# A change to a kernel

A Trainium2 kernel in raw Bass. Each change is traced through the code before it is run; then its result is given, and at the end why.

## The inputs

From the reference program:

~~~python
D_MODEL = 1024
BATCH = 1
SEQ = 1024
DEPTH = 2
DEC_BATCH = 1
DEC_SEQ = 32
PAST_LEN = 256
CHUNK = 64
N_MIXERS = 2
N_HEADS = 16
HEAD_DIM = D_MODEL // N_HEADS
PAST_CHUNKS = 8
REACH = PAST_CHUNKS * CHUNK
BAND = (PAST_CHUNKS + 1) * CHUNK
MAX_REL = 128
N_REL = 2 * MAX_REL + 1
MLP_BLOCK = 128
GMLP_WIDTH = D_MODEL
N_GROUPS = 16
GROUP_DIM = GMLP_WIDTH // N_GROUPS
D_FF = 2816
CONV_W = 3
N_A = (DEPTH + 1) // 2
N_B = DEPTH // 2
EPS = 1e-6
NEG = -1e30
kernel_name = "hybrid_chunk_band_attn_gmlp_convffn_step"
_drawn_inputs = setup_inputs
def setup_inputs(seed: int = 0) -> dict:
    key = jax.random.key(seed)
    ks = jax.random.split(key, 24)
    nrm = lambda k, shp, s: jax.random.normal(k, shp, jnp.float32) * s
    ca = min(REACH, PAST_LEN)
    return {
        "x_prompt": nrm(ks[0], (BATCH, SEQ, D_MODEL), 1.0),
        "x_sample": nrm(ks[1], (DEC_BATCH, DEC_SEQ, D_MODEL), 1.0),
        "cache_a_k": nrm(ks[2], (N_A, DEC_BATCH, ca, N_HEADS, HEAD_DIM), 1.0),
        "cache_a_v": nrm(ks[3], (N_A, DEC_BATCH, ca, N_HEADS, HEAD_DIM), 1.0),
        "state_ffn_conv": nrm(ks[4], (DEPTH, DEC_BATCH, CONV_W - 1, 2 * D_FF), 1.0),
        "ln_mix": 1.0 + nrm(ks[5], (DEPTH, D_MODEL), 0.05),
        "ln_ffn": 1.0 + nrm(ks[6], (DEPTH, D_MODEL), 0.05),
        "ln_final": 1.0 + nrm(ks[7], (D_MODEL,), 0.05),
        "a_w_qkv": nrm(ks[8], (N_A, D_MODEL, 3 * D_MODEL), D_MODEL ** -0.5),
        "a_rel_bias": nrm(ks[9], (N_A, N_HEADS, N_REL), 0.5),
        "a_w_o": nrm(ks[10], (N_A, D_MODEL, D_MODEL), D_MODEL ** -0.5),
        "b_w_in": nrm(ks[11], (N_B, D_MODEL, 2 * GMLP_WIDTH), D_MODEL ** -0.5),
        "b_v_norm": 1.0 + nrm(ks[12], (N_B, GMLP_WIDTH), 0.05),
        "b_w_s": nrm(ks[13], (N_B, N_GROUPS, MLP_BLOCK, MLP_BLOCK), MLP_BLOCK ** -0.5),
        "b_bias_s": 1.0 + nrm(ks[14], (N_B, N_GROUPS, MLP_BLOCK), 0.1),
        "b_w_out": nrm(ks[15], (N_B, GMLP_WIDTH, D_MODEL), GMLP_WIDTH ** -0.5),
        "f_w_up": nrm(ks[16], (DEPTH, D_MODEL, 2 * D_FF), D_MODEL ** -0.5),
        "f_conv_w": nrm(ks[17], (DEPTH, CONV_W, 2 * D_FF), CONV_W ** -0.5),
        "f_conv_b": nrm(ks[18], (DEPTH, 2 * D_FF), 0.02),
        "f_w_down": nrm(ks[19], (DEPTH, D_FF, D_MODEL), D_FF ** -0.5),
    }
def setup_inputs(seed=0):
    import zlib
    import numpy as np
    out = dict(_drawn_inputs(seed))
    spreads = {}
    factors = {'f_conv_b': 2.792}
    for name, (base, spread) in spreads.items():
        noise = np.random.default_rng([zlib.crc32(name.encode()), seed]).standard_normal(out[name].shape)
        drawn = base * np.exp(spread * noise) if base else spread * noise
        out[name] = __import__('jax').numpy.asarray(drawn.astype(out[name].dtype))
    for name, factor in factors.items():
        out[name] = (out[name] * factor).astype(out[name].dtype)
    return out
~~~

## The kernel

This version passes the check below. Parts that the changes do not touch are left out, as marked.

~~~python
from contextlib import ExitStack
import concourse.bass as bass
from concourse import mybir
F32 = mybir.dt.float32
F32R = mybir.dt.float32r
ALU = mybir.AluOpType
ACT = mybir.ActivationFunctionType
AX = mybir.AxisListType
P = 128
BANK = 512
EPS = 1e-6
NEG = -1e30
def build(nc, x_prompt, x_sample, cache_a_k, cache_a_v, state_ffn_conv, ln_mix, ln_ffn, ln_final,
# ... lines 14 to 17 left out
    SEQ, D = x_prompt.shape[1:]
    DEC = x_sample.shape[1]
    DEPTH = ln_mix.shape[0]
    HEADS, HD = cache_a_k.shape[3:]
    PAST = cache_a_k.shape[2]
    NREL = a_rel_bias.shape[2]
# ... lines 24 to 29 left out
    TW = SEQ + DEC
    SMP = SEQ
    AW = TW + 2 * GAP
    CH = [(0, 352), (352, 352), (704, TW - 704)]
    NCH = len(CH)
    CONV_N = [352, 352, TW + GAP - 704]
    NB = SEQ // P
    BLOCKS = [(P * b, P) for b in range(NB)] + [(SMP, DEC)]
    CK = 64
    VAR = 3 * CK
    REV = 2 * P + CK
    PAIRS = HEADS * HD // P
    FT = FF // P
    FIT = FT // 2
    CT = 2 * FT
    SCALE = HD ** -0.5
    QSCALE = 1.0 / SCALE
    assert HD == CK and FT % 2 == 0 and KEEP == 512 and PAST == 2 * P and MB == P
    ctx = ExitStack()
    def sem(name):
        return ctx.enter_context(nc.semaphore(name))
    def hold(name, shape, dt=F32):
        return ctx.enter_context(nc.sbuf_tensor(name, shape, dt))
    x = hold("x", [P, KT, TW])
    gx_hi = hold("gx_hi", [P, KT, TW], F32R)
    gx_lo = hold("gx_lo", [P, KT, TW], F32R)
    rstd = hold("rstd", [P, TW])
    ident = hold("ident", [P, P])
    ones = hold("ones", [P, P])
    gains = hold("gains", [P, 5 * KT])
    taps = [hold(f"taps{i}", [P, 6, CT]) for i in range(DEPTH)]
    raw0 = hold("raw0", [P, 2048])
# ... lines 62 to 85 stand in the diff
        ("raw1", [P, 2048], F32), ("w_hi2", [P, 1024], F32R), ("w_hi3", [P, 1024], F32R),
        ("w_lo2", [P, 1024], F32R), ("w_lo3", [P, 1024], F32R),
        ("a_gate", [P, AW], F32), ("a_val", [P, AW], F32), ("s_gate", [P, TW + GAP], F32),
        ("h_hiA", [P, TW], F32R), ("h_hiB", [P, TW], F32R), ("h_gap", [P, -2 * TW % 256], F32), ("h_loA", [P, TW], F32R), ("h_loB", [P, TW], F32R),
# ... lines 90 to 92 left out
    final_g, y2 = region(("final_g", [P, D], F32), ("y2", [P, D], F32))
    y_tile = [raw0[:, :D], raw0[:, D:], y2[:, :]]
    vT, ws_raw, v_n, wsT, bs, gain_v, gm_t, rc_v = region(
        ("vT", [P, KT, TW], F32), ("ws_raw", [P, GROUPS, P], F32), ("v_n", [P, 2, D], F32),
        ("wsT", [P, GROUPS, P], F32), ("bs", [P, KT, P], F32), ("gain_v", [P, D], F32),
        ("gm_t", [P, 2, 352], F32), ("rc_v", [P, NB + 1], F32))
    f_hi, f_lo = w_hi + [w_hi2, w_hi3], w_lo + [w_lo2, w_lo3]
    bias_scratch = nc.dram_tensor("bias_scratch", [HEADS, CK, REV], F32, kind="Internal").ap()
    o_scratch = nc.dram_tensor("o_scratch", [2, PAIRS - 1, P, TW], F32R, kind="Internal").ap()
# ... lines 102 to 107 left out
    def chunk(t, c):
        start, n = CH[c]
        return t[..., start:start + n]
# ... lines 111 to 114 left out
    def linear(pe, out, hi, lo, c, norm=None, tiles=range(KT), stop=True, gated=False):
        for k in tiles:
            if norm is not None:
                pe.wait_ge(Norm.lo, norm.tiles + KT * c + k + 1)
# ... lines 119 to 121 left out
            last = product(pe, out, (hi[:, cut], lo[:, cut]), (chunk(gx_hi[:, k, :], c), chunk(gx_lo[:, k, :], c)),
# ... lines 123 to 128 left out
    class Norm:
        def __init__(self, index, which, x_ready, split=True):
            self.which, self.x_ready, self.split = which, x_ready, split
            self.tiles, self.sums, self.nth = KT * NCH * index, KT * NCH * (index - 1), index - 2
        hi = sem("norm_hi")
        lo = sem("norm_lo")
# ... lines 135 to 150 left out
        def act_square(self, act, c, d):
            k = KT * c + d
            at_least(act, self.added, self.sums + k - 1)
            act.activation(squares[:, k % 2, :CH[c][1]], chunk(x[:, d, :], c), ACT.Square).then_inc(self.squared, 1)
        def act_hi(self, act, c, d):
            act.activation(chunk(gx_hi[:, d, :], c), chunk(x[:, d, :], c), ACT.Copy, scale=self.gain(d))\
                .then_inc(self.hi, 1)
        def dve_tile(self, dve, c, d):
            if self.split:
                dve.wait_ge(self.hi, self.tiles + KT * c + d + 1)
                dve.scalar_tensor_tensor(chunk(gx_lo[:, d, :], c), chunk(x[:, d, :], c), self.gain(d),
                                         chunk(gx_hi[:, d, :], c), ALU.mult, ALU.subtract).then_inc(self.lo, 1)
        def pool(self, pool, c):
            for d in range(KT):
# ... lines 165 to 167 left out
                if d == 0:
                    pool.tensor_copy(chunk(total, c), sq).then_inc(self.added, 1)
                else:
                    pool.wait_ge(self.added, self.sums + k)
                    pool.tensor_tensor(chunk(total, c), chunk(total, c), sq, ALU.add).then_inc(self.added, 1)
        def dve_sums(self, dve, c):
            for d in range(KT):
# ... lines 175 to 178 left out
                if d == 0:
                    dve.tensor_copy(chunk(total, c), sq).then_inc(self.added, 1)
                else:
                    dve.tensor_tensor(chunk(total, c), chunk(total, c), sq, ALU.add).then_inc(self.added, 1)
        COLS = ((slice(0, P), slice(0, NB)), (slice(0, DEC), slice(NB, NB + 1)))
        SPREAD = ((0, SEQ // 2, P, 6), (SEQ // 2, SEQ, P, 7), (SMP, TW, DEC, 6))
# ... lines 185 to 190 left out
        def dve_columns(self, dve):
# ... lines 192 to 196 left out
            for k, (rows, cut) in enumerate(self.COLS):
                dve.wait_ge(self.c_root, 2 * self.nth + k + 1)
                dve.reciprocal(rs_col[rows, cut], rs_col[rows, cut]).then_inc(self.c_inv, 1)
# ... lines 200 to 203 left out
        def act_roots(self, act):
            for k, (rows, cut) in enumerate(self.COLS):
                act.wait_ge(self.c_mean, 2 * self.nth + 2)
                act.activation(rs_col[rows, cut], rs_col[rows, cut], ACT.Sqrt).then_inc(self.c_root, 1)
        def pe_spread(self, pe, parts):
            for j in parts:
                a, b, n, bank = self.SPREAD[j]
# ... lines 211 to 215 left out
        def act_spread(self, act, parts):
            for j in parts:
                a, b, n, bank = self.SPREAD[j]
                act.wait_ge(self.c_spread, 3 * self.nth + j + 1)
                act.activation(rstd[:, a:b], psum[:, bank, :b - a], ACT.Copy).then_inc(self.c_ready, 1)
        def rstd_wait(self, engine, c):
            parts = max(j for j, (a, b, _, _) in enumerate(self.SPREAD) if a < CH[c][0] + CH[c][1])
# ... lines 223 to 245 left out
        for rows, cut in NB_COLS[g]:
            dve.tensor_scalar(rs_col[rows, cut], sums[rows, cut, 0], 1.0 / D, EPS, ALU.mult, ALU.add)\
                .then_inc(nb_mean, 1)
        for k, (rows, cut) in enumerate(NB_COLS[g]):
# ... lines 250 to 257 left out
        for k, (rows, cut) in enumerate(NB_COLS[g]):
            act.wait_ge(nb_mean, NB_AT[g + 1])
            act.activation(rs_col[rows, cut], rs_col[rows, cut], ACT.Sqrt).then_inc(nb_root, 1)
    def nb_spreads(pe, parts):
        for j in parts:
            a, b, n, bank = Norm.SPREAD[j]
# ... lines 264 to 267 left out
    def nb_rstd(act, parts):
        for j in parts:
            a, b, n, bank = Norm.SPREAD[j]
# ... lines 271 to 283 left out
    FIRST = [(u, c) for c in range(NCH) for u in (0, 1)] + [(2, c) for c in range(NCH)]
# ... lines 285 to 313 left out
        for rows, cut in FIRST_COLS[g]:
# ... lines 315 to 317 left out
        for k, (rows, cut) in enumerate(FIRST_COLS[g]):
# ... lines 319 to 321 left out
        for k, (rows, cut) in enumerate(FIRST_COLS[g]):
# ... lines 323 to 329 left out
    def first_spreads(pe, g):
# ... lines 331 to 333 left out
        last = min(b, SEQ)
        mm = pe.matmul(psum[:, 4, :last - a], ones[:, :], total[:, a:last], start=True, stop=True)
# ... lines 336 to 342 left out
    def load_half(engine, n, part):
        rows = slice(part * KT // 2, (part + 1) * KT // 2)
        raw = raw0[:, 1024 * n:1024 * (n + 1)].rearrange("p (k n) -> p k n", k=KT)[:, rows, :]
        src = qkv_unit(2 - n, 0).rearrange("(k p) n -> p k n", p=P)[:, rows, :]
        engine.dma_start(raw, src).then_inc((at_raw[n], half_in[n])[part], 16)
    def input_sp(sp):
        def block(b):
# ... lines 350 to 370 left out
    def input_act_dma(act):
        def block(b):
# ... lines 373 to 382 left out
    def input_pool(pool):
# ... lines 384 to 397 left out
        pool.dma_start(bias_scratch, rel_rev[:, None, :].to_broadcast([HEADS, CK, REV])).then_inc(rel_out, 16)
    def turn_block(pe, b):
        n = BLOCKS[b][1]
        pe.wait_ge(x_in[b], 16)
        for half in range(2):
# ... lines 403 to 406 left out
            for j in range(4):
                d = 4 * half + j
                last = pe.transpose(psum[:, half + 2 * (b % 2), j * P:j * P + n],
                                    xin[:n, b, d * P:(d + 1) * P], ident[:n, :n])
            last.then_inc(x_turned, 1)
    def turned(b, half):
        start, n = BLOCKS[b]
        src = psum[:, half + 2 * (b % 2), :].rearrange("p (j n) -> p j n", j=4)[:, :, :n]
        return x[:, 4 * half:4 * half + 4, start:start + n], src
    def turn_params(pe, i):
        pe.wait_ge(consts, 2)
        if i == 0:
            pe.wait_ge(gains_in, 16 * 3)
            pe.transpose(psum[:, 5, :5 * KT], par_rows[:5 * KT, 0, :], ident[:5 * KT, :5 * KT]).then_inc(par_turned, 1)
# ... lines 421 to 423 left out
        pe.wait_ge(lin_out, 3)
# ... lines 425 to 428 left out
    def copy_params(act, i):
        act.wait_ge(par_turned, i + 1)
        if i == 0:
            dst, src = gains[:, :], psum[:, 5, :5 * KT]
        else:
            dst, src = taps[i - 1][:, :, :].rearrange("p j t -> p (j t)"), psum[:, 5, :6 * CT]
        act.activation(dst, src, ACT.Copy).then_inc(par_done, 1)
# ... lines 436 to 454 left out
    def input_act(act):
        def block_copy(b):
            act.wait_ge(x_turned, 2 * b + 1)
            act.activation(*turned(b, 0), ACT.Copy).then_inc(x_act, 1)
        def block(b):
# ... lines 460 to 491 left out
    def input_dve(dve):
        def block(b):
# ... lines 494 to 504 left out
        dve.tensor_scalar(rel_rev[:, P:], rel_tab[:, 2 * P - 1::-1][:, :REV - P], rel_tab[:, 2 * P:], None,
                          ALU.subtract).then_inc(rel_done, 1)
# ... lines 507 to 514 left out
        block(6)
        first_means(dve, 1)
        block(7)
        first_inverse(dve, 1)
        block(8)
# ... lines 520 to 524 left out
        first_out(dve, 3)
    QKV0 = 3
    half_in = [sem(f"half_in{i}") for i in range(2)]
    at_raw = [sem(f"at_raw{i}") for i in range(2)]
    at_hi = sem("at_hi")
# ... lines 530 to 535 stand in the diff
    exp_done = sem("exp_done")
    inv_done = sem("inv_done")
    p_done = sem("p_done")
    t_done = sem("t_done")
    t_copied = sem("t_copied")
    kv_turned = sem("kv_turned")
    kv_copied = sem("kv_copied")
# ... lines 543 to 551 left out
    q_zero = sem("q_zero")
    rel_in = sem("rel_in")
    rel_done = sem("rel_done")
    rel_out = sem("rel_out")
# ... lines 556 to 560 left out
    STEPS = NB + 1
    BURST = NCH * KT
    HEAD_ROWS = [slice(0, CK), slice(CK, P)]
    LAST, LAST_PAR = PAIRS - 1, (PAIRS - 1) % 2
    ALL = STEPS * PAIRS
    def step_of(g):
        return divmod(g, STEPS)
    def key_blocks(s):
        return list(range(max(0, s - 4), s + 1)) if s < NB else list(range(3))
    def key_groups(s):
        blocks = key_blocks(s)
        return [blocks[i:i + 2] for i in range(0, len(blocks), 2)]
    GROUP_BANK = [4, 5, 4]
# ... lines 574 to 579 stand in the diff
    def bank_free(n):
        return max([j for j in range(max(0, n - 4), n) if TURN_BANK[j] == TURN_BANK[n]], default=-1) + 1
    def window(s):
        return (P * key_blocks(s)[0], P * len(key_blocks(s))) if s < NB else (0, PAST + DEC)
# ... lines 584 to 591 left out
    B_PAIR = biases_to(STEPS)
    EXTRAS = {2: ("kc",), 3: ("v", 0, 1, 2, 3), 4: ("v", 4, 5, 6, 7), 5: ("v", 8), 7: ("k", 4, 5, 6, 7), 8: ("k", 8)}
    KV_FIRST = len(EXTRAS) - 1
    def extra_at(g):
        t, s = step_of(g)
        return EXTRAS.get(s) if t < LAST or s == 2 else None
    def extras_to(g):
        return KV_FIRST + sum(extra_at(j) is not None for j in range(g))
# ... lines 600 to 611 left out
    def load_bias(sp, t, par):
        for h, half in enumerate(HEAD_ROWS):
            src = bass.AP(bias_scratch.tensor, 2 * CK * REV * t + P - 1, [[REV - 1, CK], [CK * REV, 2], [1, VAR]])
            sp.dma_start(bias[half, par, :, CK * h:CK * h + VAR], src).then_inc(bias_in, 16)
    def split_act(act, n):
# ... lines 617 to 619 left out
        act.activation(w_hi[n % 2][:, :], raw0[:, 1024 * (n % 2):1024 * (n % 2) + 1024], ACT.Copy).then_inc(at_hi, 1)
    def split_dve(dve, n):
        dve.wait_ge(at_hi, n + 1)
        dve.tensor_tensor(w_lo[n % 2][:, :], raw0[:, 1024 * (n % 2):1024 * (n % 2) + 1024], w_hi[n % 2][:, :],
                          ALU.subtract).then_inc(at_lo, 1)
# ... lines 625 to 638 left out
    def unit_act(act, n):
        act.wait_ge(*unit_loaded(n))
        act.activation(f_hi[unit_slot(n)][:, :], unit_raw(n), ACT.Copy).then_inc(at_hi, 1)
    def unit_dve(dve, n):
        dve.wait_ge(at_hi, n + 1)
        dve.tensor_tensor(f_lo[unit_slot(n)][:, :], unit_raw(n), f_hi[unit_slot(n)][:, :],
                          ALU.subtract).then_inc(at_lo, 1)
# ... lines 646 to 654 left out
    def load_units(sp, units):
        for n in units:
# ... lines 657 to 662 left out
            src, raw = unit_src(n), unit_raw(n)
            if src.shape[0] != P:
                src = src.rearrange("(k p) n -> p k n", p=P)
                raw = raw.rearrange("p (k n) -> p k n", k=KT)
            sp.dma_start(raw, src).then_inc(unit_loaded(n)[0], 16)
# ... lines 668 to 671 left out
    def load_unit(sp, n_mod, count, src):
# ... lines 673 to 676 left out
        if src.shape[0] != P:
            src = src.rearrange("(k p) n -> p k n", p=P)
            raw = raw.rearrange("p (k n) -> p k n", k=KT)
        sp.dma_start(raw, src).then_inc(at_raw[n_mod], 16)
    def qkv_unit(which, t):
        return a_w_qkv[0, :, bass.ds(D * which + P * t, P)]
    def attention_sp(sp):
        load_units(sp, [QKV0])
        for t in range(LAST):
            load_units(sp, [QKV0 + 3 * t + 1, QKV0 + 3 * t + 2])
            at_least(sp, biased, B_PAIR * t)
            load_bias(sp, t + 1, (t + 1) % 2)
            load_units(sp, [QKV0 + 3 * t + 3])
        load_units(sp, range(WO + 1, UNITS))
    def attention_pool(pool):
# ... lines 692 to 698 stand in the diff
        pool.wait_ge(bias_zero, 1)
        pool.memset(bias[HEAD_ROWS[1], :, :, :CK], 0.0).then_inc(bias_zero, 1)
        def cache(t, src, dst, done):
            flat = src[0, 0].rearrange("(b p) h e -> p b (h e)", p=P)
            pool.dma_start(dst[:, :, :], flat[:, :, P * t:P * (t + 1)]).then_inc(done, 16)
        def store_v(t):
            pool.dma_start(new_v_prompt[0, 0].rearrange("(b p) h e -> p b (h e)", p=P)[:, :, P * t:P * (t + 1)],
                           v_tok[t % 2][:, NB - 4:NB, :]).then_inc(v_out, 16)
            pool.dma_start(new_v_sample[0, 0].rearrange("p h e -> p (h e)")[:, P * t:P * (t + 1)],
                           v_tok[t % 2][:DEC, NB, :]).then_inc(v_out, 16)
        def store_k(t):
            pool.dma_start(new_k_prompt[0, 0].rearrange("(b p) h e -> p b (h e)", p=P)[:, :, P * t:P * (t + 1)],
                           kout[:, :4, :]).then_inc(k_out, 16)
            pool.dma_start(new_k_sample[0, 0].rearrange("p h e -> p (h e)")[:, P * t:P * (t + 1)],
                           kout[:DEC, 4, :]).then_inc(k_out, 16)
        def spill(t, i):
            a, b = O_PIECE[i]
            pool.wait_ge(o_out, STEPS * t + 3 * (i + 1))
            for part, o in enumerate((o_hi, o_lo)):
                pool.dma_start(o_scratch[part, t, :, a:b], o[:, a:b]).then_inc(spilled[i], 16)
        def back(c):
            pool.wait_ge(qkv_done, STEPS * LAST + 6 + c + 1)
            for i in (0, 1, 2):
                if O_PIECE[i][0] < CH[c][0] + CH[c][1] and CH[c][0] < O_PIECE[i][1]:
                    pool.wait_ge(spilled[i], 32 * LAST)
            for part, gx in enumerate((gx_hi, gx_lo)):
                pool.dma_start(chunk(gx[:, :LAST, :], c), chunk(o_scratch[part].rearrange("t p n -> p t n"), c))\
                    .then_inc(o_back[c], 16)
        cache(0, cache_a_k, kc, kc_in)
        cache(0, cache_a_v, vc, vc_in)
        pool.wait_ge(kv_copied, KV_FIRST - 2)
        store_v(0)
        pool.wait_ge(kv_copied, KV_FIRST)
        store_k(0)
        for t in range(PAIRS):
            g = STEPS * t
            if t:
# ... lines 736 to 741 stand in the diff
            cache(t + 1, cache_a_k, kc, kc_in)
            spill(t, 0)
            pool.wait_ge(kv_copied, extras_to(g + 6))
            store_v(t + 1)
            spill(t, 1)
            if t == LAST - 1:
                back(0)
            pool.wait_ge(kv_copied, extras_to(g + STEPS))
            store_k(t + 1)
            if t == LAST - 1:
                back(1)
        back(2)
    def extra_pe(pe, e, par_next, bank):
        out = psum[:, bank, :]
        for j, b in enumerate(e[1:] if e[0] != "kc" else (0, 1)):
            if e[0] == "kc":
# ... lines 758 to 770 stand in the diff
            dst = v_tok[par_next][:n, first:first + m, :] if e[0] == "v" else kout[:n, first - 4:first - 4 + m, :]
        act.activation(dst, src, ACT.Copy).then_inc(kv_copied, 1)
    def first_bank(o):
        return (6, 7, 5, 6, 7, 2, 3, 6, 7)[o]
    def first_pe(pe, o):
        u, c = FIRST[o]
        if o == 2:
            pe.wait_ge(par_done, 1)
        elif o in (5, 6):
            pe.wait_ge(x_dve, turned_by_dve(NB - 1))
        else:
            at_least(pe, lin_out, (0, 0, None, 1, 2, None, None, 4, 5)[o])
        pe.wait_ge(at_lo, u + 1)
        linear(pe, psum[:, first_bank(o), :CH[c][1]], w_hi[u % 2], w_lo[u % 2], c, norm_a if u == 0 else None)\
            .then_inc(qkv_done, 1)
    FIRST_EXTRAS = [EXTRAS[s] for s in (3, 4, 5, 7, 8)]
    def first_extra(pe, n):
        at_least(pe, kv_copied, n - 1)
        extra_pe(pe, FIRST_EXTRAS[n], 0, 4 + n % 2)
    QUERY_CHUNK = {0: 0, 2: 1, 5: 2}
# ... lines 791 to 795 left out
    def o_place(t):
        return (o_hi[:, :], o_lo[:, :]) if t < LAST else (gx_hi[:, LAST, :], gx_lo[:, LAST, :])
# ... lines 798 to 803 left out
    def attention_pe(pe):
        for o in range(5, STEPS - 1):
# ... lines 806 to 808 left out
            if o == 6:
                pe.wait_ge(par_done, 1 + DEPTH)
                pe.wait_ge(lin_out, 5)
                for n in range(3):
                    first_extra(pe, n)
# ... lines 814 to 843 stand in the diff
                n = turned_to(g) + i
                if i == 0:
                    pe.wait_ge(p_done, 2 * (g + 1))
                at_least(pe, t_copied, bank_free(n))
                for j, kb in enumerate(key_groups(s)[i]):
                    rows = key_rows(s, kb)
                    at = P * (kb - key_blocks(s)[0])
                    for h in range(2):
                        mm = pe.transpose(psum[:rows, GROUP_BANK[i], P * (2 * j + h):P * (2 * j + h + 1)],
                                          probs[g % 2][h][:, at:at + rows], ident[:, :])
                mm.then_inc(t_done, 1)
        def weigh(g):
            t, s = step_of(g)
# ... lines 857 to 859 left out
            pe.wait_ge(kv_copied, extras_to(min(g + 2, ALL)))
            if s == NB:
                pe.wait_ge(vc_in, 16 * (t + 1))
            for i, group in enumerate(key_groups(s)):
                for j, kb in enumerate(group):
                    rows = key_rows(s, kb)
                    for h in range(2):
                        if s == NB and kb < 2:
# ... lines 868 to 874 stand in the diff
        def projection(t, s):
            u, c = divmod(s, NCH)
            n = QKV0 + 3 * t + u
            pe.wait_ge(lin_out, STEPS * (t + 1) + s)
            pe.wait_ge(at_lo, n + 1)
            linear(pe, psum[:, 7, :CH[c][1]], w_hi[n % 2], w_lo[n % 2], c).then_inc(qkv_done, 1)
        def filler(d):
            n = WO + d
            if d == 0:
                pe.wait_ge(lin_out, STEPS * PAIRS)
# ... lines 885 to 887 left out
            if d >= SHORT:
                pe.wait_ge(o_out, STEPS * LAST + 3)
            linear(pe, psum[:, 7, :CH[0][1]], w_hi[n % 2], w_lo[n % 2], 0, None,
                   range(LAST if d < SHORT else KT)).then_inc(wo_done, 1)
        def short(d):
# ... lines 893 to 897 left out
            product(pe, psum[:, d, :CH[0][1]], (w_hi[n % 2][:, cut], w_lo[n % 2][:, cut]),
                    (chunk(gx_hi[:, LAST, :], 0), chunk(gx_lo[:, LAST, :], 0)), True, True).then_inc(wo_done, 1)
        for g in range(ALL + 2):
# ... lines 901 to 921 left out
            if g < ALL and extra_at(g):
                at_least(pe, o_out, g - 1)
                pe.wait_ge(kv_copied, extras_to(g))
# ... lines 925 to 927 left out
        for i in range(2 * KT):
# ... lines 929 to 936 left out
            out, hi, lo = psum[:, 7 - i % 2, :CH[c][1]], f_hi[unit_slot(n)], f_lo[unit_slot(n)]
            linear(pe, out, hi, lo, c, None, range(LAST), False)
            if i == 0:
                pe.wait_ge(o_out, STEPS * LAST + LAST_BLOCK[c] + 1)
            linear(pe, out, hi, lo, c, None, range(LAST, KT)).then_inc(wo_done, 1)
# ... lines 942 to 954 stand in the diff
            for i in groups:
                group = key_groups(s)[i]
# ... lines 957 to 963 stand in the diff
            m, n = rows_of(s), window(s)[1]
            act.wait_ge(max_done, g + 1)
            for h in range(2):
                dst = probs[g % 2][h][:m, :n]
                if n > BANK:
                    dst = dst.rearrange("p (i n) -> p i n", i=2)
                act.activation(dst, scores_of(s, h), ACT.Exp, bias=neg_max[:m, h:h + 1],
                               accum_out=row_sum[:m, h:h + 1]).then_inc(exp_done, 1)
        def high(g):
            t, s = step_of(g)
            start, n = BLOCKS[s]
            act.wait_ge(pv_done, 2 * (g + 1))
            if 0 < t < LAST:
                act.wait_ge(spilled[s // 3], 32 * t)
            act.activation(o_place(t)[0][:, start:start + n], psum[:, 6, :n], ACT.Copy).then_inc(o_hi_done, 1)
        for g in range(ALL + 2):
            t, s = step_of(g)
            third = [2] if 1 <= g <= ALL and len(key_groups((g - 1) % STEPS)) > 2 else []
# ... lines 982 to 986 left out
            if 1 <= g <= ALL:
                copy(g - 1, range(min(2, len(key_groups((g - 1) % STEPS)))))
            if g < ALL:
                exps(g)
            if 1 <= g <= STEPS * LAST and s % 3 == 1:
                act.wait_ge(qkv_done, STEPS * (t + 1) + s - 1)
                unit_act(act, QKV0 + 3 * t + 1 + s // 3)
            elif t == LAST and s == 1:
                act.wait_ge(qkv_done, STEPS * PAIRS)
                unit_act(act, WO + 1)
            elif t == LAST and s > 1:
# ... lines 998 to 1001 left out
            if g < ALL and extra_at(g):
                act.wait_ge(kv_turned, extras_to(g) + 1)
                if s == 3:
                    at_least(act, v_out, 32 * t)
# ... lines 1006 to 1011 stand in the diff
                if WO + WO_ROWS + 2 + i == LATE_SLOT:
                    attention_read(act)
                unit_act(act, WO + WO_ROWS + 2 + i)
            if i == 0:
                act.wait_ge(wo_done, C0_DONE)
            elif i == KT:
                act.wait_ge(wo_done, C0_DONE + KT)
            norm.act_tile(act, *divmod(i, KT))
# ... lines 1020 to 1022 left out
        ffn[0].split(act, None, 0, 1)
        for d in range(KT):
            norm.act_tile(act, NCH - 1, d)
            if d == 4:
                nb_roots(act, 0)
# ... lines 1028 to 1049 stand in the diff
            t, s = step_of(g)
            par = t % 2
            n = window(s)[1]
            dve.wait_ge(qk_done, 2 * (g + 1))
            if s == 0:
                dve.wait_ge(bias_in, 32 * (t + 1))
            if s == NB:
                part, b = psum[:DEC, 0:4:2, PAST - P:n], bias[:DEC, par, :, 0:P + DEC]
            elif n > BANK:
                part, b = psum[:, 1:4:2, n // 2 - 2 * P:n // 2], bias[:, par, :, :]
            else:
                m = min(n, 2 * P)
                part, b = psum[:, 0:4:2, n - m:n], bias[:, par, :, 2 * P - m:]
            dve.tensor_tensor(part, part, b, ALU.add).then_inc(biased, 1)
            if masked(s):
                dve.memset(psum[HEAD_ROWS[1], 0:4:2, :CK], NEG).then_inc(biased, 1)
            dve.wait_ge(biased, biased_to(g + 1))
            dve.tensor_reduce(neg_max[:rows_of(s), :], both_scores(s), AX.XY if n > BANK else AX.X, ALU.max,
                              negate=True).then_inc(max_done, 1)
        def low(g):
            t, s = step_of(g)
            start, n = BLOCKS[s]
            hi, lo = o_place(t)
            dve.wait_ge(o_hi_done, g + 1)
            dve.tensor_tensor(lo[:, start:start + n], psum[:, 6, :n], hi[:, start:start + n],
                              ALU.subtract).then_inc(o_out, 1)
        def scale(g):
            s = g % STEPS
            m, n = rows_of(s), window(s)[1]
            dve.wait_ge(exp_done, 2 * (g + 1))
            dve.reciprocal(row_inv[:m, :], row_sum[:m, :]).then_inc(inv_done, 1)
            dve.wait_ge(inv_done, g + 1)
            for h in range(2):
                p = probs[g % 2][h][:m, :n]
                dve.tensor_scalar(p, p, row_inv[:m, h:h + 1], None, ALU.mult).then_inc(p_done, 1)
        def add(n, c, d, bank):
            dve.wait_ge(wo_done, n + 1)
            at_least(dve, at_added, n - KT if n >= KT else 0)
            dve.tensor_tensor(chunk(x[:, d, :], c), chunk(x[:, d, :], c), psum[:, bank, :CH[c][1]], ALU.add)\
                .then_inc(at_added, 1)
        for g in range(ALL + 2):
            t, s = step_of(g)
            if g < ALL:
# ... lines 1093 to 1098 stand in the diff
                unit_dve(dve, WO + WO_ROWS + 1)
            if g < ALL:
                scale(g)
            if t == LAST and s:
                unit_dve(dve, WO + s)
            if g == 0:
                first_out(dve, STEPS - 1)
# ... lines 1106 to 1112 stand in the diff
                for d in range(SHORT):
                    add(KT + d, 0, d, d)
        for i in range(2 * KT):
            if i + 1 < 2 * KT:
# ... lines 1117 to 1119 left out
            if i:
                norm.dve_tile(dve, *divmod(i - 1, KT))
# ... lines 1122 to 1132 left out
    class Ffn:
# ... lines 1134 to 1204 left out
        def split(self, act, dve, it, u):
# ... lines 1206 to 1208 left out
            if act is not None:
# ... lines 1210 to 1217 left out
                act.activation(shape(f_hi[slot]), self.raw_of(u), ACT.Copy).then_inc(self.w_hi, 1)
# ... lines 1219 to 1231 left out
        def turn_tails(self, pe):
            pe.wait_ge(self.tail, 2 * 4 * (self.done + FIT))
            for i in range(2):
                pe.transpose(psum[:2 * CT, 6, P * i:P * (i + 1)], tails[:, 2 * i:2 * i + 2, :].rearrange("p j t -> p (j t)"),
                             ident[:, :]).then_inc(self.tails_turned, 1)
# ... lines 1237 to 1241 left out
        def pe(self, pe, banks_free, beside=lambda e, n: None):
            ring = RING
            def iteration(it, first, last):
                done = self.done + it
                for o, (u, c) in enumerate(self.items(first)):
# ... lines 1247 to 1255 left out
                    elif first and o in self.norm_at:
                        stage = self.norm_at.index(o)
# ... lines 1258 to 1539 left out
    HALF = CK
# ... lines 1541 to 1550 left out
    def g_splits(act, dve, i, o, last=False, made=False):
# ... lines 1552 to 1559 left out
    def g_sp(sp, region_free):
# ... lines 1561 to 1566 left out
        for h in range(2):
            src = bass.AP(b_bias_s.tensor, h * P, [[0, HALF], [2 * P, KT], [1, P]])
# ... lines 1569 to 1587 left out
    def mixing(turn, mix, first=0):
# ... lines 1589 to 1706 left out
    def g_act(act, norm, norm_out):
# ... lines 1708 to 1711 left out
        def v_set(i, first, last=False):
            for o in range(OUT6):
# ... lines 1714 to 1729 left out
                dst = chunk(vT, c)[:, 2 * i + u, :] if isinstance(i, int) else chunk(vT, c)[:, bass.ds(2 * i + u, 1), :]
                src = gm_t[:, o % 2, :n] if isinstance(i, int) else gm_t[:, o % 2:o % 2 + 1, :n]
# ... lines 1732 to 1806 left out
    def g_dve(dve, norm, norm_out):
# ... lines 1808 to 1811 left out
        def v_set(i, first, last=False):
# ... lines 1813 to 1848 left out
        def mix(b):
            start, n = BLOCKS[b]
            dve.wait_ge(mix_done, 2 * (b + 1))
            for bank in range(2):
                src = psum[:, mix_bank(b) + bank, :].rearrange("p (k n) -> p k n", n=P)[:, :, :n]
# ... lines 1854 to 1876 left out
        def w_out_set(i, last, made=False):
# ... lines 1878 to 1959 left out
        before = DOWN * (DEPTH * FIT - 1)
# ... lines 1961 to 2019 left out
    def store_blocks(sp, blocks):
        for b in blocks:
            start, n = BLOCKS[b]
            sp.wait_ge(y_done, b + 1)
            dst = y_prompt[0, start:start + n, :] if b < NB else y_sample[0]
# ... lines 2025 to 2052 left out
    block = ctx.enter_context(nc.Block())
    @block.sync
    def _(sp):
# ... lines 2056 to 2069 left out
    def _(pool):
# ... lines 2071 to 2076 left out
    def _(act):
# ... lines 2078 to 2086 left out
    def _(pe):
# ... lines 2088 to 2095 left out
    def _(dve):
# ... lines 2097 to 2108 left out
def kernel(**inputs):
# ... lines 2110 to 2118 left out
    (b, seq, d), (db, dec, _) = inputs["x_prompt"].shape, inputs["x_sample"].shape
    n_a, _, past, heads, hd = inputs["cache_a_k"].shape
# ... lines 2121 to 2131 left out
~~~

## The check

Each version is built for the chip and then run in the instruction-level simulator with its race detector on. The run must end, and the outputs must be finite and agree with the reference within bounds. A version can fail by a data race, a semaphore race, a deadlock, NaN or inf, wrong values, a read of memory that it has not written, or a refusal by the build. The simulator fills memory that was never written with NaN and refuses most reads of bytes that still belong to an earlier tile. The race detector takes semaphore waits and drains, with what follows from them, as order. Queue order serves between TensorE's matmuls and transposes, except in the row-tile case below; on another engine it does not order a compute instruction's write after an earlier compute instruction's read, whatever the distance. It also counts as data races, when nothing orders them, two engines on one PSUM bank and 32-partition quadrant, reads included; two matmuls from different row tiles of one tiling mode into one bank and quadrant; and two Pool instructions in which different Q7 cores both read or both write the same 16 partitions, the cores being counted from each operand's start partition. A wait on an engine's compute instruction covers its earlier compute instructions. Most reads of SBUF or PSUM bytes last written under another tensor's name are refused, padding included.

## Change 1, to the kernel above

~~~diff
--- before.py
+++ after.py
@@ -62,24 +62,32 @@
     w_hi = [hold(f"w_hi{i}", [P, 1024], F32R) for i in range(2)]
     w_lo = [hold(f"w_lo{i}", [P, 1024], F32R) for i in range(2)]
     psum = ctx.enter_context(nc.psum_tensor("psum", [P, 8, BANK], F32))
+    def region(*allocs):
+        with ExitStack() as local:
+            return [local.enter_context(nc.sbuf_tensor(*a)) for a in allocs]
     squares = hold("squares", [P, 2, 352])
+    (k_lo1,) = region(("k_lo1", [P, TW], F32R))
     total = hold("total", [P, TW])
     rs_col = hold("rs_col", [P, NB + 1])
     eps_col = hold("eps_col", [P, 1])
-    def region(*allocs):
-        with ExitStack() as local:
-            return [local.enter_context(nc.sbuf_tensor(*a)) for a in allocs]
     xin, par_rows = region(("xin", [P, NB + 1, D], F32), ("par_rows", [P, 7, P], F32))
-    (q1, kT1, v0, v1, pA0, pB0, pA1, pB1, pT, o_hi, o_lo, q0, kT0, kc, vc, kcT, stage, bias, rel_tab, rel_rev,
-     kout, neg_max, row_sum, row_inv) = region(
-        ("q1", [P, SEQ + P], F32), ("kT1", [P, TW], F32), ("v0", [P, NB + 1, P], F32), ("v1", [P, NB + 1, P], F32),
+    UNDER_INPUT = (NB + 1) * D + 7 * P
+    (k_hi1, v0, v1, pA0, pB0, pA1, pB1, pT, o_hi, o_lo, kcT, kcT_hi, kcT_lo, under_rest,
+     kout, q_hi, q_lo, k_hi0, k_lo0, kc, vc, stage, bias, neg_max, row_sum, row_inv) = region(
+        ("k_hi1", [P, TW], F32R), ("v0", [P, NB + 1, P], F32), ("v1", [P, NB + 1, P], F32),
         ("pA0", [P, 5 * P], F32), ("pB0", [P, 5 * P], F32), ("pA1", [P, 5 * P], F32), ("pB1", [P, 5 * P], F32),
-        ("pT", [P, 3, 4 * P], F32), ("o_hi", [P, TW], F32R), ("o_lo", [P, TW], F32R),
-        ("q0", [P, SEQ + P], F32), ("kT0", [P, TW], F32), ("kc", [P, 2, P], F32), ("vc", [P, 2, P], F32),
-        ("kcT", [P, PAST], F32), ("stage", [P, TW], F32), ("bias", [P, 2, 2, 2 * P], F32),
-        ("rel_tab", [HEADS, NREL], F32), ("rel_rev", [HEADS, REV], F32),
-        ("kout", [P, 5, P], F32), ("neg_max", [P, 2], F32), ("row_sum", [P, 2], F32), ("row_inv", [P, 2], F32))
-    q_tok, kT, v_tok = [q0, q1], [kT0, kT1], [v0, v1]
+        ("pT", [P, 10 * P], F32), ("o_hi", [P, TW], F32R), ("o_lo", [P, TW], F32R),
+        ("kcT", [P, PAST], F32), ("kcT_hi", [P, PAST], F32R), ("kcT_lo", [P, PAST], F32R),
+        ("under_rest", [P, UNDER_INPUT - 3 * TW - 2 * (NB + 1) * P - 30 * P - 3 * PAST], F32),
+        ("kout", [P, 5, P], F32), ("q_hi", [P, SEQ + P], F32R), ("q_lo", [P, SEQ + P], F32R),
+        ("k_hi0", [P, TW], F32R), ("k_lo0", [P, TW], F32R), ("kc", [P, 2, P], F32), ("vc", [P, 2, P], F32),
+        ("stage", [P, TW], F32), ("bias", [P, 2, 2, 2 * P], F32),
+        ("neg_max", [P, 2], F32), ("row_sum", [P, 2], F32), ("row_inv", [P, 2], F32))
+    _, rel_tab, rel_rev = region(("before_rel", [P, UNDER_INPUT], F32), ("rel_tab", [HEADS, NREL], F32),
+                                 ("rel_rev", [HEADS, REV], F32))
+    assert NREL + REV <= 5 * P
+    q_part, k_part, kcT_part = (q_hi, q_lo), ((k_hi0, k_hi1), (k_lo0, k_lo1)), (kcT_hi, kcT_lo)
+    v_tok = [v0, v1]
     probs = [(pA0, pB0), (pA1, pB1)]
     (raw1, w_hi2, w_hi3, w_lo2, w_lo3, a_gate, a_val, s_gate, h_hiA, h_hiB, h_gap, h_loA, h_loB,
      conv_t, prod, cur, tails, tails_row) = region(
@@ -530,6 +538,9 @@
     at_lo = sem("at_lo")
     qkv_done = sem("qkv_done")
     lin_out = sem("lin_out")
+    qk_hi = sem("qk_hi")
+    qk_lo = sem("qk_lo")
+    kc_lo = sem("kc_lo")
     qk_done = sem("qk_done")
     biased = sem("biased")
     max_done = sem("max_done")
@@ -574,6 +585,32 @@
     def groups_to(s):
         return sum(len(key_groups(j)) for j in range(s))
     T_PAIR = groups_to(STEPS)
+    SCORE_TERMS = ((0, 0), (0, 1), (1, 0))
+    late_keys = squares[:, :, :].rearrange("p i n -> p (i n)")
+    def raw_place(t, u, c):
+        if u == 1 and c:
+            return squares[:, c - 1, :CH[c][1]]
+        if t == 0 and u and c == 0:
+            return kout[:, :, :].rearrange("p b n -> p (b n)")[:, :CH[c][1]]
+        return chunk(stage, c)
+    def split_count(t, u, c):
+        return 2 * NCH * t + NCH * (u - 1) + c
+    def evicted(g):
+        if g == 0:
+            return 0, 2, NCH - 1
+        if 1 <= g <= STEPS * LAST:
+            of, k = step_of(g - 1)
+            return (of + 1, *divmod(k, NCH))
+        return None
+    def split_place(t, u, c):
+        return [chunk(part, c) for part in (q_part if u == 2 else (k_part[0][t % 2], k_part[1][t % 2]))]
+    def high_part(act, t, u, c):
+        act.wait_ge(lin_out, STEPS * t + (FIRST.index((u, c)) if t == 0 else NCH * u + c) + 1)
+        act.activation(split_place(t, u, c)[0], raw_place(t, u, c), ACT.Copy).then_inc(qk_hi, 1)
+    def low_part(dve, t, u, c):
+        hi, lo = split_place(t, u, c)
+        dve.wait_ge(qk_hi, split_count(t, u, c) + 1)
+        dve.tensor_tensor(lo, raw_place(t, u, c), hi, ALU.subtract).then_inc(qk_lo, 1)
     def turned_to(g):
         return T_PAIR * (g // STEPS) + groups_to(g % STEPS)
     TURN_BANK = [GROUP_BANK[i] for g in range(ALL) for i in range(len(key_groups(g % STEPS)))]
@@ -692,7 +729,7 @@
         pool.wait_ge(first_sq, NB + 1)
         pool.wait_ge(x_act, ACT_HALVES)
         pool.wait_ge(x_dve, turned_by_dve(NB))
-        for q in q_tok:
+        for q in q_part:
             pool.memset(q[:, TW:], 0.0).then_inc(q_zero, 1)
         pool.wait_ge(q_zero, 2)
         pool.memset(bias[HEAD_ROWS[0], :, :, VAR:], NEG).then_inc(bias_zero, 1)
@@ -736,6 +773,8 @@
                 spill(t - 1, 2)
                 pool.wait_ge(pv_done, 2 * g)
                 cache(t, cache_a_v, vc, vc_in)
+            pool.wait_ge(kv_copied, extras_to(g + 3))
+            pool.tensor_tensor(kcT_lo[:, :], kcT[:, :], kcT_hi[:, :], ALU.subtract).then_inc(kc_lo, 1)
             if t == LAST:
                 break
             pool.wait_ge(kv_turned, extras_to(g + 3))
@@ -758,13 +797,14 @@
                 last = pe.transpose(out[:, P * j:P * (j + 1)], kc[:, b, :], ident[:, :])
             else:
                 start, n = BLOCKS[b]
-                src = stage if e[0] == "v" else kT[par_next]
-                last = pe.transpose(out[:n, P * j:P * (j + 1)], src[:, start:start + n], ident[:, :])
+                src = stage[:, start:start + n] if e[0] == "v" else late_keys[:, start - CH[1][0]:start - CH[1][0] + n]
+                last = pe.transpose(out[:n, P * j:P * (j + 1)], src, ident[:, :])
         last.then_inc(kv_turned, 1)
     def extra_act(act, e, par_next, bank):
         out = psum[:, bank, :]
         if e[0] == "kc":
-            dst, src = kcT[:, :], out[:, :PAST]
+            act.activation(kcT[:, :], out[:, :PAST], ACT.Copy)
+            dst, src = kcT_hi[:, :], out[:, :PAST]
         else:
             first, n, m = e[1], BLOCKS[e[1]][1], len(e) - 1
             src = out[:n, :P * m].rearrange("p (b n) -> p b n", n=P)
@@ -814,30 +854,30 @@
         pe.wait_ge(lin_out, 6)
         for n in (3, 4):
             first_extra(pe, n)
+        def score_terms(outs, block, keys, width, done):
+            for i, (a, b) in enumerate(SCORE_TERMS):
+                for h, rows in enumerate(HEAD_ROWS):
+                    mm = pe.matmul(outs[h], q_part[a][rows, block:block + P], keys[b][rows, width],
+                                   start=(i == 0), stop=(i == len(SCORE_TERMS) - 1))
+                    if done and i == len(SCORE_TERMS) - 1:
+                        mm.then_inc(qk_done, 1)
         def scores(g):
             t, s = step_of(g)
-            par = t % 2
+            own = (k_part[0][t % 2], k_part[1][t % 2])
             at_least(pe, exp_done, 2 * g)
             first, n = window(s)
             if s == NB:
-                pe.wait_ge(kv_copied, extras_to(STEPS * t + 3))
-                for h in range(2):
-                    pe.matmul(psum[:, 2 * h, :PAST], q_tok[par][HEAD_ROWS[h], SMP:], kcT[HEAD_ROWS[h], :],
-                              start=True, stop=True)
-                for h in range(2):
-                    pe.matmul(psum[:, 2 * h, PAST:n], q_tok[par][HEAD_ROWS[h], SMP:], kT[par][HEAD_ROWS[h], SMP:],
-                              start=True, stop=True).then_inc(qk_done, 1)
+                pe.wait_ge(kc_lo, t + 1)
+                score_terms([psum[:, 2 * h, :PAST] for h in range(2)], SMP, kcT_part, slice(0, PAST), False)
+                score_terms([psum[:, 2 * h, PAST:n] for h in range(2)], SMP, own, slice(SMP, TW), True)
                 return
             if s in QUERY_CHUNK:
-                pe.wait_ge(lin_out, STEPS * t + 2 * NCH + QUERY_CHUNK[s] + 1)
+                pe.wait_ge(qk_lo, split_count(t, 2, QUERY_CHUNK[s]) + 1)
             parts = 2 if n > BANK else 1
             m = n // parts
             for i in range(parts):
-                for h in range(2):
-                    mm = pe.matmul(psum[:, 2 * h + i, :m], q_tok[par][HEAD_ROWS[h], P * s:P * (s + 1)],
-                                   kT[par][HEAD_ROWS[h], first + m * i:first + m * (i + 1)], start=True, stop=True)
-                    if i == parts - 1:
-                        mm.then_inc(qk_done, 1)
+                score_terms([psum[:, 2 * h + i, :m] for h in range(2)], P * s, own,
+                            slice(first + m * i, first + m * (i + 1)), i == parts - 1)
         def turn(g, groups):
             t, s = step_of(g)
             for i in groups:
@@ -868,7 +908,8 @@
                             v = vc[:, kb, HEAD_ROWS[h]]
                         else:
                             v = v_tok[t % 2][:rows, kb if s < NB else NB, HEAD_ROWS[h]]
-                        mm = pe.matmul(psum[HEAD_ROWS[h], 6, :m], v, pT[:rows, i, P * (2 * j + h):P * (2 * j + h) + m],
+                        at = BANK * i + P * (2 * j + h)
+                        mm = pe.matmul(psum[HEAD_ROWS[h], 6, :m], v, pT[:rows, at:at + m],
                                        start=(kb == blocks[0]), stop=(kb == blocks[-1]))
                         if kb == blocks[-1]:
                             mm.then_inc(pv_done, 1)
@@ -942,13 +983,20 @@
     def attention_act(act, norm):
         act.wait_ge(qkv_done, 5)
         split_act(act, 2)
+        high_part(act, 0, 1, 0)
+        high_part(act, 0, 1, 1)
         for i in range(1, 1 + DEPTH):
             copy_params(act, i)
         act.wait_ge(qkv_done, 6)
         split_act(act, 3)
+        high_part(act, 0, 1, 2)
         for n, e in enumerate(FIRST_EXTRAS):
+            if n == 3:
+                high_part(act, 0, 2, 0)
+                act.wait_ge(qk_lo, split_count(0, 2, 0) + 1)
             act.wait_ge(kv_turned, n + 1)
             extra_act(act, e, 0, 4 + n % 2)
+        high_part(act, 0, 2, 1)
         def copy(g, groups):
             s = g % STEPS
             m = rows_of(s)
@@ -957,7 +1005,8 @@
                 rows = key_rows(s, group[0])
                 act.wait_ge(t_done, turned_to(g) + i + 1)
                 dst, src = (v[:rows].rearrange("p (i n) -> p i n", n=P)[:, :2 * len(group), :m]
-                            for v in (pT[:, i, :], psum[:, GROUP_BANK[i], :]))
+                            for v in (pT[:, BANK * i:BANK * i + P * 2 * len(group)],
+                                      psum[:, GROUP_BANK[i], :P * 2 * len(group)]))
                 act.activation(dst, src, ACT.Copy).then_inc(t_copied, 1)
         def exps(g):
             s = g % STEPS
@@ -1006,6 +1055,8 @@
                 elif s == 7:
                     act.wait_ge(k_out, 32 * (t + 1))
                 extra_act(act, extra_at(g), (t + 1) % 2, 6)
+            if evicted(g) and evicted(g)[1]:
+                high_part(act, *evicted(g))
         for i in range(2 * KT):
             if i + 1 < 2 * KT:
                 act.wait_ge(wo_done, wo_free(i + 1))
@@ -1028,22 +1079,28 @@
     def first_out(dve, o):
         dve.wait_ge(first_ready, FIRST[o][1] + 1)
         dve.wait_ge(qkv_done, o + 1)
-        qkv_out(dve, *FIRST[o], first_bank(o), 0)
-    def qkv_out(dve, u, c, bank, par):
+        if FIRST[o] == (1, 0):
+            dve.wait_ge(rel_out, 16)
+        qkv_out(dve, 0, *FIRST[o], first_bank(o))
+    def qkv_out(dve, t, u, c, bank):
         start, n = CH[c]
-        src, r = psum[:, bank, :n], rstd[:, start:start + n]
+        src, r, dst = psum[:, bank, :n], rstd[:, start:start + n], raw_place(t, u, c)
         if u < 2:
-            dst = chunk((stage, kT[par])[u], c)
             dve.tensor_tensor(dst, src, r, ALU.mult).then_inc(lin_out, 1)
         else:
-            dve.scalar_tensor_tensor(chunk(q_tok[par], c), src, SCALE, r, ALU.mult, ALU.mult).then_inc(lin_out, 1)
+            dve.scalar_tensor_tensor(dst, src, SCALE, r, ALU.mult, ALU.mult).then_inc(lin_out, 1)
     def attention_dve(dve, norm):
         for o in range(4, STEPS - 1):
             if o == 6:
                 split_dve(dve, 3)
+                low_part(dve, 0, 1, 2)
             first_out(dve, o)
             if o == 4:
                 split_dve(dve, 2)
+                low_part(dve, 0, 1, 0)
+                low_part(dve, 0, 1, 1)
+            elif o > 5:
+                low_part(dve, 0, 2, o - 6)
         dve.wait_ge(bias_zero, 2)
         dve.wait_ge(q_zero, 2)
         def maxima(g):
@@ -1093,6 +1150,8 @@
                 maxima(g)
             if g >= 2:
                 low(g - 2)
+            if g and evicted(g - 1) and evicted(g - 1)[1]:
+                low_part(dve, *evicted(g - 1))
             if 1 <= g <= STEPS * LAST and s % 3 == 1:
                 unit_dve(dve, QKV0 + 3 * t + 1 + s // 3)
             elif g == ALL:
@@ -1106,7 +1165,7 @@
             elif g <= STEPS * LAST:
                 dve.wait_ge(qkv_done, STEPS + g)
                 of, k = step_of(g - 1)
-                qkv_out(dve, *divmod(k, NCH), 7, (of + 1) % 2)
+                qkv_out(dve, of + 1, *divmod(k, NCH), 7)
             elif t == LAST:
                 add(s - 1, 0, s - 1, 7)
             elif g == ALL:
~~~

### Trace

1. The diff, hunk by hunk.
 - Layout: `k_lo1` overlays `total`. q and k become F32R pairs `q_hi/q_lo`, `k_hi*/k_lo*`, and `kcT` gains hi and lo parts. `pT` is flat. `rel_tab/rel_rev` overlay `kout`. `q_tok` and `kT` go.
 - Semaphores `qk_hi`, `qk_lo`, `kc_lo`.
 - Helpers `raw_place`, `split_count`, `evicted`, `high_part`, `low_part`.
 - Pool: zeroes `q_part` tails and computes `kcT_lo`.
 - Extras: v reads `stage`, k reads `late_keys` (in `squares`); ACT writes `kcT` and `kcT_hi`.
 - PE scores: three terms per product, banks 0-3. `weigh` reads flat `pT`.
 - ACT: high parts in the opening, in the loop, and new `pT` slices.
 - DVE: `qkv_out` writes `raw_place`; `first_out` gains a `rel_out` wait; low parts are added.

2. Space. Here NB=8, TW=1056, `UNDER_INPUT` = 9·1024+896 = 10112 words. After it: kout 640, q 2304, k0 pair 2112, kc and vc 512, stage 1056, bias 1024, small 6, making 7654. The region is 17766 words = 71064 bytes. Printed holds: x 33792, gx 67584, rstd 4224, ident and ones 1024, gains 160, taps 2112, raw0 8192, w 16384, squares 2816, total 4224, small columns about 40, making 140552. The sum is 211616 bytes. The Trainium skill's SBUF page gives about 208 KiB usable. It fits by about 1,200 bytes, less small padding; holds in omitted lines cannot be added.

3. Overlays. Does `kout` as raw storage hit live `rel_rev`? `first_out` for (1,0) has `dve.wait_ge(rel_out, 16)`, and `rel_out` comes from the DMA that reads `rel_rev`; that DMA follows the DVE instruction that reads `rel_tab`. `NREL + REV` = 577 ≤ 640. Closed. `k_lo1` is first written by `low_part` for pair 1, k=3, at DVE g=5, after the opening's use of `total`. Its last reader is scores(71), which precedes exps(71), and ACT writes the norm's squares only after its loop. Closed.

4. Score product legality. In `score_terms` the two heads use row halves 0-63 and 64-127, and `outs` are banks 0 and 2, or 1 and 3. No bank gets two row tiles. Each bank gets three matmuls, start on the first, stop on the third, and nothing interleaves another group in it. At s=8 the second group covers columns 256-287 of a bank whose first group is finished, so clearing written-bits there does not harm finished data. Operands are F32R on both sides, as in the weight products. Closed.

5. Split counts. `split_count(0,1,0)` = 0, `(0,2,0)` = 3, `(1,1,0)` = 6. DVE order: at o=4 low(1,0), low(1,1); at o=6 low(1,2), then low(2,0); at o=7 low(2,1); at g=1 low(0,2,2). `qk_lo` therefore ends at 6 for pair 0. Scores(0) wait for 4, scores(2) for 5, scores(5) for 6. Low (0,2,2) is at DVE g=1, well before scores(5). No cycle there.

6. Cached keys. Pool waits `kv_copied` to `extras_to(g+3)`, which includes the "kc" copy, and the unmarked `kcT` activation precedes the marked one on ACT, so it is covered. Scores at s=8 wait `kc_lo` t+1. The next overwrite by ACT is at s=2 of the next pair, after scores(9t+8) finished through exps. Closed.

7. `stage` in the steady loop. Now k chunk 0 also goes to `stage`, at DVE g=4 (k=3). Is the v transpose of blocks 0-3 (extra at g=3, columns 0-511) finished? DVE at g=4 first runs `low(2)`, waiting `o_hi_done` 3, from `high(2)`, from weigh(2). `weigh` waits `kv_copied` to `extras_to(4)`, which includes that extra. Closed. At g=7, q chunk 0 is written over the bytes low(1,1,0) read at g=5 on DVE itself; `dve.wait_ge(biased, ...)` in maxima(6) waits on a later DVE instruction and covers that read. ACT's read is covered by `qk_hi`. Closed.

8. `squares` in the loop. Chunk 1 lands at g=5, chunk 2 at g=6; `late_keys` for block 4 starts at 512-352=160 and block 8 ends at 704. PE reads them at s=7 and 8, and the next overwrite is at g=14. Closed. Earlier use of `squares` by the input phase is in omitted lines.

9. `kout` in the opening. `extra_act` for k blocks writes `kout` after `act.wait_ge(qk_lo, 4)`, which covers low(0,1,0). Closed.

10. `stage` in the opening. FIRST is (0,0),(1,0),(0,1),(1,1),(0,2),(1,2),(2,0),(2,1),(2,2). v goes to `stage` at o=0, 2, 4. Formerly q went to `q_tok`; now o=6, u=2, c=0 gives `kout`, columns 0-351. Who still reads raw v in `stage`? `first_extra(pe, 0)` transposes `stage[:, start:start + n]` for blocks 0-3, columns 0-511.
 On PE, `for o in range(5, STEPS - 1):` has three omitted lines, then `if o == 6:` waits `par_done` 3 and `lin_out` 5 and issues extras 0-2. The next printed line, `pe.wait_ge(lin_out, 6)`, is outside the loop. So the projection for o=6 can sit only in the omitted lines ahead of the extras, and its `qkv_done` increment, the seventh, comes before the transposes.

11. Does any DVE wait cover those transposes? Before the write DVE runs:
 - `split_dve(dve, 3)`: waits `at_hi` 4, from ACT after `qkv_done` 6.
 - `low_part(dve, 0, 1, 2)`: waits `qk_hi` 3, from ACT's `high_part(act, 0, 1, 2)`, before ACT's first `kv_turned` wait.
 - `first_out(6)`: waits `first_ready` 1 and `qkv_done` 7. The `rel_out` wait is for (1,0) only.
 None names `kv_turned` or `kv_copied`, or waits on a PE instruction after extra 0. With `qkv_done` at 7, DVE may write scaled q into `kout` columns 0-351 while PE reads v from `stage`. PE's reads do not wait for this write either: `lin_out` 5 is v chunk 2, and the write is the seventh `lin_out`. The pair is unordered, but the two share no bytes.

12. What of o=7? It writes `stage` columns 352-703 after `qkv_done` 8. The o=7 projection follows extras 0-2 in PE order, so blocks 0-7 are turned by then. The o=8 write is later still. No fault shows there.

13. Weighing. Layout, counts, banks, the steady loop and the cache split all close. The thin SBUF margin is the smaller risk. The opening of steps 10 and 11 is the likelier place of a hazard, since a detector needs no bad timing to see one and lines there are omitted. A hazard there would be met before the loop begins. The forecast is a data race on SBUF.

Verdict before the run: it fails with a data race (chance of passing: 14 in 100).

### Result

The version was refused by the build.

~~~text
AssertionError: memset: ap has dtype dt.float32r, which MEMSET cannot write (the compiler back end fails NEFF generation with NCC_IXCG864, an ISA check); memset a float32 bitcast of the access pattern instead, ap.bitcast(dt.float32), which fills it with the constant's float32 bits (a float32r matmul truncates the low 12 mantissa bits of whatever the tile holds)
  line 2188, in kernel: build(nc, *args)
  line 2128, in build: @block.gpsimd
  line 2131, in _: attention_pool(pool)
  line 733, in attention_pool: pool.memset(q[:, TW:], 0.0).then_inc(q_zero, 1)
~~~

## Trying a fix

The message names the memset in `attention_pool`: its operand has dtype float32r, which MEMSET cannot write. Change 1 made the loop `for q in q_part:`, and `q_part` holds `q_hi` and `q_lo`, both declared F32R; `q_tok` held F32 tensors. Columns TW to SEQ + P still need zeros, so a repair writes the same bytes through a float32 view; the F32 bit pattern of 0.0 is also zero in float32r. The other printed memsets write `bias` and `psum`, both F32. The build stopped before any race check, so the order in steps 10 and 11 is untested. A wait on extra 0's `kv_turned` increment, the first, orders `first_out(dve, 6)` after it, though the two share no bytes. The patch puts the wait at o = 6 alone.

~~~diff
--- before.py
+++ after.py
@@ -731,5 +731,5 @@
         pool.wait_ge(x_dve, turned_by_dve(NB))
         for q in q_part:
-            pool.memset(q[:, TW:], 0.0).then_inc(q_zero, 1)
+            pool.memset(q[:, TW:].bitcast(F32), 0.0).then_inc(q_zero, 1)
         pool.wait_ge(q_zero, 2)
         pool.memset(bias[HEAD_ROWS[0], :, :, VAR:], NEG).then_inc(bias_zero, 1)
@@ -1095,4 +1095,5 @@
                 split_dve(dve, 3)
                 low_part(dve, 0, 1, 2)
+                dve.wait_ge(kv_turned, 1)
             first_out(dve, o)
             if o == 4:
~~~

The float32 view keeps address, size and count, so `q_zero` still reaches 2 and the refusal goes. The added wait orders the write of `kout` at o=6 after the transposes of blocks 0 to 3. It should not deadlock: extra 0 needs `lin_out` 5 and `par_done` 3, and neither depends on the waiting `first_out`. The remaining risk is a reader of `squares` or `total` in left-out lines, which only the run will show. Chance of passing: 66 in 100.

The patched version passed the check.

The run confirms the two hunks together, in the simulator only, since the patched version was not run on a chip. The float32 view cures the fault. `dve.wait_ge(kv_turned, 1)` plays no part in curing the refusal; it is aimed at the order in steps 10 and 11. `first_out(dve, 6)` does not need extra 0 finished: `raw_place(0, 2, 0)` is `kout`, which the transposes of `stage` do not read, and the build's message names no race.

## Why change 1 failed

The rule that decides the case comes from the build's message: MEMSET does not write a float32r access pattern, and a slice keeps its tile's dtype. Before the change the loop ran over `q_tok = [q0, q1]`, both declared `F32`, and that dtype protected the same line. The body of the loop did not change; the dtype under it did. The assertion rises while the Pool program is being built, before any instruction runs.

On a chip. The build refuses this version, so no program exists and nothing reaches a chip.

The trace in hindsight. The forecast of a data race was wrong about how the version fails. Step 1 listed "zeroes `q_part` tails", but no later step visited that line. Step 4 checked float32r only as a matmul operand and closed; whether each other instruction may write float32r was assumed. Setting `pool.memset(q[:, TW:], 0.0)` beside the new `F32R` declarations would have raised the question. The kept memset of `bias`, an `F32` tile, shows no float32r precedent.

Steps 10, 11 and 13 looked for a race in the opening between the o=6 query write and the value transposes. The refusal came before any race check and so gives no support to it, and the patched version carries a wait on `kv_turned`, so its pass does not show the race either. The printed DVE lines show no wait that orders the write after the transposes, but `raw_place(0, 2, 0)` is `kout`, so the two share no bytes. There is therefore no race on `stage` between them. The byte total of step 2 recounts correctly.

To carry over. When a change moves a tile from float32 to float32r, list every instruction that writes it, including the padding fill whose line the change barely alters, and check that each may write that dtype; a memset needs a float32 bitcast.
